# A change to a kernel

A Trainium2 kernel in Tile. Each change is traced through the code before it is run; then its result is given, and at the end why.

## The inputs

From the reference program:

~~~python
D_MODEL = 1024
BATCH = 1
SEQ = 256
DEPTH = 2
CONV_CH = 512
N_HEADS = 8
HEAD_DIM = 64
ATTN_CH = N_HEADS * HEAD_DIM
D_MIX = CONV_CH + ATTN_CH
D_IN = 2 * CONV_CH + 3 * ATTN_CH
CONV_K = 31
GRID_W = 64
WIN_R = 8
WIN_C = 16
Q_CB = 16
N_CB = GRID_W // Q_CB
BAND_C = Q_CB + WIN_C
D_FF = 2816
N_EXPERTS = 8
TOP_K = 2
D_FF_EXPERT = 3584
MOE_BLK = 128
N_DENSE = (DEPTH + 1) // 2
N_MOE = DEPTH // 2
D_PLE = 256
LN_EPS = 1e-5
DEEPNORM_ALPHA = (2.0 * DEPTH) ** 0.25
DEEPNORM_BETA = (8.0 * DEPTH) ** -0.25
CTX_LEN = 256
ATT_HEADS = 8
ATT_KV_HEADS = 2
ATT_HEAD_DIM = 64
ATT_WIDTH = ATT_HEADS * ATT_HEAD_DIM
KV_WIDTH = ATT_KV_HEADS * ATT_HEAD_DIM
WINDOW = 128
BLOCK = 128
ROPE_BASE = 10000.0
M_HEADS = 4
M_HEAD_DIM = 128
M_WIDTH = M_HEADS * M_HEAD_DIM
CONV_K_2 = 5
CHUNK = 128
N_DIR = 2
MIX_WIDTH = ATT_WIDTH + M_WIDTH
EPS = 1e-6
IN_COLS = 2 * ATT_WIDTH + 2 * KV_WIDTH + 5 * M_WIDTH + 2 * N_DIR * M_HEADS
_drawn_inputs = setup_inputs
def setup_inputs(seed=0):
    out = dict(first_inputs(seed))
    for name, value in second_inputs(seed + 1).items():
        if name != "x":
            out[name + "_2"] = value
    return out
def setup_inputs(seed=0):
    import zlib
    import numpy as np
    out = dict(_drawn_inputs(seed))
    spreads = {}
    factors = {'b_in': 4.811,
     'conv_b': 4.771,
     'conv_ln_g': 8.0,
     'conv_ln_b': 8.0,
     'rpb': 8.0,
     'ple_gate_b': 8.0,
     'b_ada_2': 5.401,
     'norm_g_2': 8.0,
     'conv_b_2': 176.654,
     'sink_2': 8.0,
     'head_g_2': 8.0,
     'final_g_2': 23.657}
    for name, (base, spread) in spreads.items():
        noise = np.random.default_rng([zlib.crc32(name.encode()), seed]).standard_normal(out[name].shape)
        drawn = base * np.exp(spread * noise) if base else spread * noise
        out[name] = __import__('jax').numpy.asarray(drawn.astype(out[name].dtype))
    for name, factor in factors.items():
        out[name] = (out[name] * factor).astype(out[name].dtype)
    return out
~~~

## The kernel

This version passes the check below. Parts that the changes do not touch are left out, as marked.

~~~python
import math
from contextlib import ExitStack, contextmanager
import numpy as np
import concourse.bass as bass
import concourse.tile as tile
from concourse import mybir
from concourse.bass import ds
F32 = mybir.dt.float32
F32R = mybir.dt.float32r
BF = mybir.dt.bfloat16
I32 = mybir.dt.int32
AF = mybir.ActivationFunctionType
ALU = mybir.AluOpType
AX = mybir.AxisListType.X
PSUM = bass.MemoryType.PSUM
P = 128
T = 256
D = 1024
DEPTH = 2
ALPHA = (2.0 * DEPTH) ** 0.25
NEG = -1e30
CAPS = [256, 128, 128, 128, 128, 64, 64, 64]
FF = 2816
FE = 3584
NE = 8
# ... lines 26 to 84 left out
        packs.append(np.concatenate(cols, axis=1))
# ... lines 86 to 100 left out
COL_AT = {}
def _columns(inp):
    parts, off = [], 0
    def add(name, v):
        nonlocal off
        parts.append(v)
        COL_AT[name] = off
        off += v.shape[1]
    def vec(name, v):
        add(name, np.ascontiguousarray(np.asarray(v).reshape(-1, P).T))
# ... lines 111 to 132 left out
class Kern:
    def __init__(self, ctx, tc, A, out, dump=None, upto=None):
        self.ctx, self.tc, self.nc, self.A, self.out = ctx, tc, tc.nc, A, out
        self.dump = dump or (lambda *a: None)
        self.upto = upto
        e = ctx.enter_context
        self.cst = e(tc.tile_pool(name="cst", bufs=1))
        self.sm = e(tc.tile_pool(name="sm", bufs=4))
        self.ps = e(tc.tile_pool(name="ps", bufs=1, space=PSUM))
    @contextmanager
    def phase(self, name, nraw, nhl, nx, nrow):
        self.nraw, self.nhl, self.nx, self.nrow = nraw, nhl, nx, nrow
        with self.tc.tile_pool(name="wp" + name, bufs=1) as self.wp, self.tc.tile_pool(name="big" + name, bufs=1) as self.big:
            yield
    def bank(self, tag, name):
        bufs = {"a": 4, "b": 2, "c": 2}[tag]
        return self.ps.tile([P, 512], F32, name=name, tag=tag, bufs=bufs)
    def small(self, shape, name, dt=F32):
        return self.sm.tile(shape, dt, name=name, tag=name)
    def C(self, name):
        which, o, n = CONST_AT[name]
        return (self.const2 if which else self.const)[:, o:o + n]
    def col(self, name, k, n=1):
        o = COL_AT[name] + k
        return self.cols[:, o:o + n]
    def wraw(self, src, k, n, rows=None):
        t = self.wp.tile([P, 2048], F32, name="wraw", tag="wraw", bufs=self.nraw)
        v = t[:, :k * n].rearrange("p (k n) -> p k n", n=n)
        self.nc.sync.dma_start(v, src)
        return v
    def wsplit(self, raw, k, n):
        nc = self.nc
        hi = self.wp.tile([P, 2048], F32R, name="whi", tag="whi", bufs=self.nhl)[:, :k * n].rearrange("p (k n) -> p k n", n=n)
        lo = self.wp.tile([P, 2048], F32R, name="wlo", tag="wlo", bufs=self.nhl)[:, :k * n].rearrange("p (k n) -> p k n", n=n)
        step = max(1, 1024 // n)
        for a in range(0, k, step):
            b = min(k, a + step)
            nc.scalar.activation(hi[:, a:b], raw[:, a:b], AF.Copy)
            nc.vector.tensor_sub(lo[:, a:b], raw[:, a:b], hi[:, a:b])
        return hi, lo
    def wload(self, w2d, k0, kn, c0, n):
        src = w2d[k0 * P:(k0 + kn) * P, c0:c0 + n].rearrange("(k p) n -> p k n", p=P)
        raw = self.wraw(src, kn, n)
        return self.wsplit(raw, kn, n)
    def mm3(self, ps, ahi, alo, bhi, blo, start, stop):
        mm = self.nc.tensor.matmul
        mm(ps, ahi, bhi, start=start, stop=False)
        mm(ps, ahi, blo, start=False, stop=False)
        mm(ps, alo, bhi, start=False, stop=stop)
    def split(self, hi, lo, src, hi_engine="act"):
        if hi_engine == "act":
            self.nc.scalar.activation(hi, src, AF.Copy)
        else:
            self.nc.vector.tensor_copy(hi, src)
        self.nc.vector.tensor_sub(lo, src, hi)
    def rsqrt(self, v, n, name, pool=None):
# ... lines 189 to 191 left out
        else:
            y, t = pool.tile([P, n], F32, name=name + "_y"), pool.tile([P, n], F32, name=name + "_t")
        nc.vector.tensor_scalar(t.bitcast(I32), v.bitcast(I32), 1, None, op0=ALU.logical_shift_right)
        nc.vector.tensor_scalar(y.bitcast(I32), t.bitcast(I32), -1.0, float(0x5F3759DF), op0=ALU.mult, op1=ALU.add)
        for _ in range(3):
# ... lines 197 to 200 left out
    def row(self, v, n=1024):
        t = self.big.tile([P, n], F32, name="row", tag=f"row{n}", bufs=self.nrow if n == 1024 else 1)
        self.nc.gpsimd.dma_start(t, bass.AP(tensor=v.tensor, offset=v.offset, ap=[[0, P], [1, n]]))
        return t
    def setup(self):
        nc, A = self.nc, self.A
        self.x_in = self.xp.tile([P, 2, D], F32, name="xin", tag="z", bufs=2)
        for t in range(2):
            nc.sync.dma_start(self.x_in[:, t], A["x"][0, t * P:(t + 1) * P])
        self.const = self.cst.tile(list(CONST.shape), F32, name="const")
        _, o, n = CONST_AT["ident"]
        nc.scalar.dma_start(self.const[:, o:o + n], A["consts"][:, o:o + n])
        self.cols = self.cst.tile(list(A["cols"].shape), F32, name="cols")
        nc.scalar.dma_start(self.cols, A["cols"])
        nc.scalar.dma_start(self.const[:, n:], A["consts"][:, n:])
        self.wr = self.cst.tile([P, 8, 8], F32, name="wr")
        nc.scalar.dma_start(self.wr, A["w_router"][0].rearrange("(k p) e -> p k e", p=P))
        self.ident = self.C("ident")
        self.ones = self.cst.tile([P, P], F32, name="ones")
        nc.vector.memset(self.ones, 1.0)
        self.om = self.cst.tile([P, P], F32, name="om")
        nc.vector.memset(self.om, 1.0 / 512)
        self.identb = self.cst.tile([P, P], BF, name="identb")
        nc.vector.tensor_copy(self.identb, self.ident)
        self.mb = self.cst.tile([P, 2, P], BF, name="mb")
        nc.vector.tensor_copy(self.mb[:, 0], self.C("m_le"))
        nc.vector.tensor_copy(self.mb[:, 1], self.C("m_ge"))
    def ln_hat(self, z, xhat):
        nc = self.nc
        st = self.small([P, 2, 6], "ln_st")
        for s in range(2):
            nc.vector.bn_stats(st[:, s], z[:, s * 512:(s + 1) * 512])
        mv = self.small([P, 2], "ln_mv")
        nc.vector.bn_aggr(mv, st)
        v = self.small([P, 1], "ln_v")
        nc.vector.tensor_scalar(v, mv[:, 1:2], 1e-5, None, op0=ALU.add)
        r = self.rsqrt(v, 1, "ln")
        nc.vector.tensor_scalar(xhat, z, mv[:, 0:1], r, op0=ALU.subtract, op1=ALU.mult)
    def to_T(self, xhat, gcol, bcol, keep=False):
        nc = self.nc
        hi = self.big.tile([P, 8, T], F32R, name="xhi", tag="xhi", bufs=self.nx)
        lo = self.big.tile([P, 8, T], F32R, name="xlo", tag="xlo", bufs=self.nx)
        full = self.keep_pool.tile([P, 8, T], F32, name="xfull") if keep else None
        for j in range(4):
# ... lines 245 to 249 left out
            f = full[:, 2 * j:2 * j + 2] if keep else self.big.tile([P, 2, T], F32, name="xTf", tag="xTf")
# ... lines 251 to 257 left out
    def affine_rows(self, h, g, b):
        nc = self.nc
        gr, br = self.row(g), self.row(b)
        for t in range(2):
            nc.vector.tensor_mul(h[:, t], h[:, t], gr)
            nc.vector.tensor_add(h[:, t], h[:, t], br)
    def wstat(self, ps, hi, lo, xhi, xlo, kk, k, start, stop, cols):
        mm = self.nc.tensor.matmul
        mm(ps, hi[:, kk, cols], xhi[:, k], start=start, stop=False)
        mm(ps, hi[:, kk, cols], xlo[:, k], start=False, stop=False)
        mm(ps, lo[:, kk, cols], xhi[:, k], start=False, stop=stop)
    def gemm_T(self, w2d, c0, n, xhi, xlo, evict, tag="a"):
        for p0 in range(0, n, 256):
            pn = min(256, n - p0)
            hi, lo = self.wload(w2d, 0, 8, c0 + p0, pn)
            pt = self.bank(tag, "gT")
            for bb in range(pn // P):
                ps = pt[:, bb * 256:(bb + 1) * 256]
                for k in range(8):
                    self.wstat(ps, hi, lo, xhi, xlo, k, k, k == 0, k == 7, slice(bb * P, (bb + 1) * P))
                evict(p0 // P + bb, ps)
    def gemm_tok(self, w2d, c0, n, xhi, xlo, evict, tag="a", K=8):
        pts = [self.bank(tag, "gk") for _ in range(2)]
        per = 2048 // n
# ... lines 282 to 292 left out
    def ln_T(self, z, g, b, gname, bname, keep=False, T_=True):
        for t in range(2):
            self.ln_hat(z[:, t], z[:, t])
        r = (None, None, None)
        if T_:
            r = self.to_T(z, lambda k: self.col(gname, k), lambda k: self.col(bname, k), keep)
        self.affine_rows(z, g, b)
        return r
    def first(self):
        nc, A, tc = self.nc, self.A, self.tc
        h = self.x_in
        hi, lo, _ = self.ln_T(h, A["ln_in_g"], A["ln_in_b"], "ln_in_g", "ln_in_b")
        self.dump("h0", h)
        for i in range(DEPTH):
            mhi, mlo = self.mixer(i, hi, lo)
            z = self.xp.tile([P, 2, D], F32, name="z1", tag="z", bufs=2)
# ... lines 309 to 311 left out
            for n in range(2):
                def ev(t, ps, n=n):
                    nc.vector.tensor_add(z[:, t, n * 512:(n + 1) * 512], ps, h[:, t, n * 512:(n + 1) * 512])
                self.gemm_tok(A["w_out"][i], n * 512, 512, mhi, mlo, ev)
            h = z
            with tc.tile_pool(name=f"route{i}", bufs=1) as self.keep_pool:
# ... lines 318 to 320 left out
            z = self.xp.tile([P, 2, D], F32, name="z2", tag="z", bufs=2)
# ... lines 322 to 332 left out
    def mixer(self, i, hi, lo):
        nc, A, tc = self.nc, self.A, self.tc
        w = A["w_in"][i]
        mhi = self.big.tile([P, 8, T], F32R, name="mhi", tag="xhi", bufs=2)
        mlo = self.big.tile([P, 8, T], F32R, name="mlo", tag="xlo", bufs=2)
        with tc.tile_pool(name=f"mix{i}", bufs=1) as mp:
            bias = mp.tile([P, 2, 8, 128], F32, name="bias")
# ... lines 340 to 343 left out
            sig = mp.tile([P, 4, T], F32, name="sig")
            u = mp.tile([P, 4, T + 30], F32, name="u", tag="u")
            nc.gpsimd.memset(u, 0.0)
            q = mp.tile([P, 4, T], F32, name="q")
            k = mp.tile([P, 4, T], F32, name="k")
            vb = mp.tile([P, 4, 512], F32, name="vb")
            vrow = mp.tile([P, 512], F32, name="vrow")
# ... lines 351 to 357 left out
            y = mp.tile([P, 4, T], F32, name="y")
# ... lines 359 to 370 left out
            v = mp.tile([P, 2, 512], F32, name="v", tag="sig")
# ... lines 372 to 382 left out
            sq = mp.tile([P, 4, T], F32, name="sq", tag="u")
# ... lines 384 to 387 left out
            var = mp.tile([P, T], F32, name="var")
# ... lines 389 to 396 left out
            for jp in range(2):
                s = mp.tile([P, 8, 128], F32, name="s", bufs=2)
# ... lines 399 to 414 left out
                nc.vector.tensor_reduce(mx, s, axis=AX, op=ALU.max, negate=True)
                sums = self.small([P, 8], "asum")
                for h in range(8):
                    nc.scalar.activation(s[:, h], s[:, h], AF.Exp, bias=mx[:, h:h + 1], accum_out=sums[:, h:h + 1])
                nc.vector.reciprocal(sums, sums)
                nc.vector.tensor_mul(s, s, sums[:, :, None].to_broadcast([P, 8, 128]))
                pT = mp.tile([P, 8, P], F32, name="pT")
# ... lines 422 to 433 left out
                for b in range(4):
                    src = po[:, b * P:(b + 1) * P].rearrange("p (j r c) -> p r j c", j=2, r=4)
                    dst = lambda tl: tl[:, 4 + b].rearrange("p (r j c) -> p r j c", r=4, j=4)[:, :, jp * 2:jp * 2 + 2]
                    nc.scalar.activation(dst(mhi), src, AF.Copy)
                    nc.vector.tensor_sub(dst(mlo), src, dst(mhi))
# ... lines 439 to 441 left out
    def ple(self, i, hi, lo, h, z):
        nc, A, tc = self.nc, self.A, self.tc
        with tc.tile_pool(name=f"ple{i}", bufs=1) as pp:
            pt_in = pp.tile([P, 2, 256], F32, name="p_in")
# ... lines 446 to 450 left out
            phi = pp.tile([P, 2, T], F32R, name="phi")
            plo = pp.tile([P, 2, T], F32R, name="plo")
            self.split(phi.rearrange("p k t -> p (k t)"), plo.rearrange("p k t -> p (k t)"), pt)
            e = pp.tile([P, 2, D], F32, name="e")
            gb = self.row(A["ple_gate_b"][i])
            for n in range(2):
                sl = slice(n * 512, (n + 1) * 512)
                def ev(t, ps):
                    nc.vector.tensor_add(e[:, t, sl], ps, gb[:, sl])
                    nc.scalar.activation(e[:, t, sl], e[:, t, sl], AF.Sigmoid)
                self.gemm_tok(A["ple_gate_w"][i], n * 512, 512, hi, lo, ev)
                def ev2(t, ps):
                    nc.vector.tensor_mul(e[:, t, sl], ps, e[:, t, sl])
                    nc.vector.scalar_tensor_tensor(z[:, t, sl], h[:, t, sl], ALPHA, e[:, t, sl],
                                                   op0=ALU.mult, op1=ALU.add)
                self.gemm_tok(A["ple_w"][i], n * 512, 512, phi, plo, ev2, K=2)
    def ffn_pass(self, pool, w1, w3, w2, hi, lo, nff, evict):
        nc = self.nc
        acc = [[self.bank("a", "acc") for _ in range(2)] for _ in range(2)]
        nchunk = nff // 256
        prev = None
        def down(c, ghi, glo, b0):
            whi, wlo = self.wsplit(self.wraw(w2(c * 2, 2), 2, 1024), 2, 1024)
            for kk in range(2):
                f = c * 2 + kk
                for t in range(2):
                    for n in range(2):
                        self.mm3(acc[t][n], ghi[:, b0 + kk, t * P:(t + 1) * P], glo[:, b0 + kk, t * P:(t + 1) * P],
                                 whi[:, kk, n * 512:(n + 1) * 512], wlo[:, kk, n * 512:(n + 1) * 512],
                                 start=(f == 0), stop=(f == nff // P - 1))
        for c in range(nchunk):
            ws = [self.wsplit(self.wraw(w(c * 256, 256), 8, 256), 8, 256) for w in (w1, w3)]
            if c % 2 == 0:
                ghi = pool.tile([P, 4, T], F32R, name="ghi", bufs=2)
                glo = pool.tile([P, 4, T], F32R, name="glo", bufs=2)
            for bb in range(2):
                b = c % 2 * 2 + bb
                pt = self.bank("b", "hps")
                for m in range(2):
                    for k in range(8):
                        wh, wl = ws[m]
                        self.wstat(pt[:, m * 256:(m + 1) * 256], wh, wl, hi, lo, k, k, k == 0, k == 7,
                                   slice(bb * P, (bb + 1) * P))
                s = pool.tile([P, T], F32, name="silu", bufs=2)
                nc.scalar.activation(s, pt[:, :256], AF.Silu)
                g = pool.tile([P, T], F32, name="gg", bufs=2)
                nc.vector.tensor_mul(g, s, pt[:, 256:])
                self.split(ghi[:, b], glo[:, b], g)
            if prev is not None:
                down(*prev)
            prev = (c, ghi, glo, c % 2 * 2)
        down(*prev)
        for t in range(2):
            for n in range(2):
                evict(t, n, acc[t][n])
    def ffn(self, hi, lo, z):
        nc, A = self.nc, self.A
        with self.tc.tile_pool(name="ffn", bufs=1) as pool:
            def up(w):
                return lambda c0, n: w[0][:, c0:c0 + n].rearrange("(k p) n -> p k n", p=P)
            def w2(f, kn):
                return A["ffn_w2"][0][f * P:(f + kn) * P].rearrange("(k p) n -> p k n", p=P)
            def ev(t, n, ps):
                sl = slice(n * 512, (n + 1) * 512)
                nc.vector.tensor_add(z[:, t, sl], z[:, t, sl], ps)
            self.ffn_pass(pool, up(A["ffn_w1"]), up(A["ffn_w3"]), w2, hi, lo, FF, ev)
    def router(self, full):
        nc = self.nc
        rt = self.keep_pool
        lg = rt.tile([P, 2, 8], F32, name="lg")
# ... lines 521 to 525 left out
        V = nc.vector
        lt8 = self.C("lt8").rearrange("p (a b) -> p a b", a=8)
        eid = self.C("eid")
        c1 = rt.tile([P, 2, 8, 8], F32, name="c1")
        c2 = rt.tile([P, 2, 8, 8], F32, name="c2")
        rank = rt.tile([P, 2, 8], F32, name="rank")
# ... lines 532 to 538 left out
        sel = rt.tile([P, 2, 8], F32, name="sel")
        V.tensor_scalar(sel, rank, 1.0, None, op0=ALU.is_le)
        pt = self.bank("c", "ppos")
        mm = nc.tensor.matmul
        before = self.C("before")
# ... lines 544 to 548 left out
        place = rt.tile([P, 2, 8], F32, name="place")
        V.scalar_tensor_tensor(place, pt[:, :16].rearrange("p (t e) -> p t e", t=2), 1.0, sel, op0=ALU.add, op1=ALU.mult)
        cnt = rt.tile([P, 8], F32, name="cnt")
        V.tensor_copy(cnt, pt[:, 16:24])
        d1 = rt.tile([P, 8, 8], F32, name="d1")
        d2 = rt.tile([P, 8, 8], F32, name="d2")
# ... lines 555 to 559 left out
        at = rt.tile([P, 8], F32, name="at")
        V.tensor_reduce(at, d1, axis=AX, op=ALU.add)
        oh = rt.tile([P, 8, 8], F32, name="oh")
        V.tensor_tensor(oh, at[:, None, :].to_broadcast([P, 8, 8]), eid[:, :, None].to_broadcast([P, 8, 8]), op=ALU.is_equal)
        V.tensor_mul(d1, oh, eid[:, None, :].to_broadcast([P, 8, 8]))
        ordf = rt.tile([P, 8], F32, name="ordf")
        V.tensor_reduce(ordf, d1, axis=AX, op=ALU.add)
        ordi = rt.tile([P, 8], I32, name="ordi")
# ... lines 568 to 570 left out
        cs = rt.tile([P, 8], F32, name="cs")
        V.tensor_reduce(cs, d2, axis=AX, op=ALU.add)
        V.tensor_sub(cs, cs, self.C("caps"))
        ovf = rt.tile([P, 1], F32, name="ovf")
        V.tensor_reduce(ovf, cs, axis=AX, op=ALU.max)
        V.tensor_scalar(ovf, ovf, 0.0, None, op0=ALU.max)
        self.ovi = self.cst.tile([P, 1], I32, name="ovi")
        V.tensor_copy(self.ovi, ovf)
        v1 = rt.tile([P, 2], F32, name="v1")
        V.tensor_reduce(v1, lg, axis=AX, op=ALU.max)
        m1 = rt.tile([P, 2, 8], F32, name="m1")
        m2 = rt.tile([P, 2, 8], F32, name="m2")
        V.tensor_scalar(m1, rank, 0.0, None, op0=ALU.is_equal)
        V.tensor_scalar(m2, rank, 1.0, None, op0=ALU.is_equal)
        lm = rt.tile([P, 2, 8], F32, name="lm")
        V.tensor_mul(lm, lg, m2)
        v2 = rt.tile([P, 2], F32, name="v2")
# ... lines 588 to 596 left out
        self.place = self.cst.tile([P, 2, 8], F32, name="places")
        self.gate = self.cst.tile([P, 2, 8], F32, name="gates")
# ... lines 599 to 606 left out
    def moe(self, _, h, z):
        nc, A, tc = self.nc, self.A, self.tc
        self.h, self.z = h, z
        with tc.tile_pool(name="moe", bufs=1) as mp:
            self.mp = mp
            for p in range(8):
                self.expert(p, 0, CAPS[p])
            ov = nc.values_load(self.ovi[0:1, 0:1], min_val=0, max_val=256)
            with tc.If(ov > 0):
                for p in (1, 2, 5, 6):
                    self.expert(p, CAPS[p], 128)
    def w_up(self, name, p, c0, n, k0=0, kn=8):
        w = self.A[name][0]
        return w[ds(self.ex[p], 1), k0 * P:(k0 + kn) * P, c0:c0 + n].rearrange("o (k p) n -> p (o k) n", p=P)
    def w_down(self, p, f, kn):
        return self.A["moe_w2"][0][ds(self.ex[p], 1), f * P:(f + kn) * P].rearrange("o (k p) n -> p (o k) n", p=P)
    def gather(self, p, s0, cap):
        nc, mp = self.nc, self.mp
        wide = max(cap, P)
        oh = mp.tile([P, 2, 256], F32, name="oh", bufs=2)[:, :, :wide]
        iota = self.C("iota2") if cap == 64 else self.C("iota")[:, s0:s0 + cap]
        for t in range(2):
            nc.vector.tensor_scalar(oh[:, t], iota, self.place[:, t, p:p + 1], None, op0=ALU.is_equal)
        if cap == 64:
            xs = mp.tile([P, 8, 64], F32, name="xs", bufs=2)
        else:
            xh = self.big.tile([P, 8, T], F32R, name="xeh", tag="xhi", bufs=2)[:, :, :cap]
            xl = self.big.tile([P, 8, T], F32R, name="xel", tag="xlo", bufs=2)[:, :, :cap]
        per = 512 // cap
        for j in range(8 // per):
            pt = self.bank("c", "pg")
            for jj in range(per):
                k = j * per + jj
                for t in range(2):
                    nc.tensor.matmul(pt[:, jj * cap:(jj + 1) * cap], self.h[:, t, k * P:(k + 1) * P], oh[:, t, :cap],
                                     start=(t == 0), stop=(t == 1))
            v = pt.rearrange("p (k s) -> p k s", s=cap)
            sl = slice(j * per, (j + 1) * per)
            if cap == 64:
                nc.scalar.activation(xs[:, sl], v, AF.Copy)
            else:
                nc.scalar.activation(xh[:, sl], v, AF.Copy)
                nc.vector.tensor_sub(xl[:, sl], v, xh[:, sl])
        ohT = mp.tile([P, 2, T], F32, name="ohT", bufs=2)
        gs = mp.tile([P, 2], F32, name="gs", bufs=2)
        pt = self.bank("c", "pgT")
        for s in range(wide // P):
            for t in range(2):
                nc.tensor.transpose(pt[:, s * 256 + t * P:s * 256 + (t + 1) * P], oh[:, t, s * P:(s + 1) * P], self.ident)
        nc.scalar.activation(ohT[:, :wide // P], pt[:, :wide * 2].rearrange("p (s t) -> p s t", t=T), AF.Copy)
        pt = self.bank("c", "pgs")
        for s in range(wide // P):
            for t in range(2):
                nc.tensor.matmul(pt[:, s:s + 1], oh[:, t, s * P:(s + 1) * P], self.gate[:, t, p:p + 1], start=(t == 0), stop=(t == 1))
        nc.vector.tensor_copy(gs[:, :wide // P], pt[:, :wide // P])
        return ((xs,) if cap == 64 else (xh, xl)), ohT, gs
    def add_z(self, t, n, ps):
        sl = slice(n * 512, (n + 1) * 512)
        self.nc.vector.tensor_add(self.z[:, t, sl], self.z[:, t, sl], ps)
    def expert(self, p, s0, cap):
        nc, mp = self.nc, self.mp
        x, ohT, gs = self.gather(p, s0, cap)
        mm = nc.tensor.matmul
        if cap == 256:
            yg = [mp.tile([P, D], F32, name="yg", tag="ygs", bufs=2) for _ in range(2)]
            def ev(s, n, ps):
                nc.scalar.activation(yg[s][:, n * 512:(n + 1) * 512], ps, AF.Copy, scale=gs[:, s:s + 1])
            self.ffn_pass(mp, lambda c0, n: self.w_up("moe_w1", p, c0, n), lambda c0, n: self.w_up("moe_w3", p, c0, n),
                          lambda f, kn: self.w_down(p, f, kn), x[0], x[1], FE, ev)
            for t in range(2):
                for n in range(2):
                    pt = self.bank("c", "pz")
                    for s in range(2):
                        mm(pt, ohT[:, s, t * P:(t + 1) * P], yg[s][:, n * 512:(n + 1) * 512], start=(s == 0), stop=(s == 1))
                    self.add_z(t, n, pt)
            return
        small = cap == 64
        ys = [self.bank("b", "y") for _ in range(1 if small else 2)]
        prev = None
        nchunk = FE // 512
        def down(c, g):
            pt = self.bank("c", "ptg")
            if small:
                for b in range(4):
                    nc.tensor.transpose(pt[:, b * 64:(b + 1) * 64], g[64:, b * P:(b + 1) * P], self.ident[64:, 64:])
                gT = mp.tile([P, 4, 64], F32, name="gT", bufs=2)
                nc.scalar.activation(gT, pt[:, :256].rearrange("p (b s) -> p b s", b=4), AF.Copy)
            else:
                for b in range(4):
                    nc.tensor.transpose(pt[:, b * P:(b + 1) * P], g[:, b * P:(b + 1) * P], self.ident)
                ghi = mp.tile([P, 4, P], F32R, name="eghi", tag="ghi", bufs=2)
                glo = mp.tile([P, 4, P], F32R, name="eglo", tag="glo", bufs=2)
                self.split(ghi.rearrange("p a b -> p (a b)"), glo.rearrange("p a b -> p (a b)"), pt)
            for k0 in (0, 2):
                raw = self.wraw(self.w_down(p, c * 4 + k0, 2), 2, 1024)
                if not small:
                    whi, wlo = self.wsplit(raw, 2, 1024)
                for kk in range(2):
                    f = c * 4 + k0 + kk
                    st, sp = f == 0, f == FE // P - 1
                    for n in range(2):
                        cs = slice(n * 512, (n + 1) * 512)
                        if small:
                            mm(ys[0][n * 64:(n + 1) * 64], gT[:, k0 + kk], raw[:, kk, cs], start=st, stop=sp)
                        else:
                            self.mm3(ys[n], ghi[:, k0 + kk], glo[:, k0 + kk], whi[:, kk, cs], wlo[:, kk, cs], st, sp)
        for c in range(nchunk):
            g = mp.tile([P, 512], F32, name="eg", bufs=2)
            s = mp.tile([P, 512], F32, name="es", bufs=2)
            if small:
                pt = self.bank("a", "h13")
                for kh in range(2):
                    ws = [self.wraw(self.w_up(w, p, c * 512, 512, kh * 4, 4), 4, 512) for w in ("moe_w1", "moe_w3")]
                    for kk in range(4):
                        k = kh * 4 + kk
# ... lines 722 to 725 left out
            else:
                hs = []
                for w in ("moe_w1", "moe_w3"):
                    pt = self.bank("a", "h")
                    hs.append(pt)
                    for kh in range(2):
                        raw = self.wraw(self.w_up(w, p, c * 512, 512, kh * 4, 4), 4, 512)
                        whi, wlo = self.wsplit(raw, 4, 512)
                        for kk in range(4):
                            k = kh * 4 + kk
                            self.mm3(pt, x[0][:, k], x[1][:, k], whi[:, kk], wlo[:, kk], k == 0, k == 7)
                nc.scalar.activation(s, hs[0], AF.Silu)
                nc.vector.tensor_mul(g, s, hs[1])
            if prev is not None:
                down(*prev)
            prev = (c, g)
        down(*prev)
        yg = mp.tile([P, 2, 512], F32, name="ygs", tag="ygs", bufs=2)
        if small:
            nc.scalar.activation(yg[:, 0], ys[0], AF.Copy, scale=gs[:, 0:1])
        else:
            for n in range(2):
                nc.scalar.activation(yg[:, n], ys[n], AF.Copy, scale=gs[:, 0:1])
        for t in range(2):
            for n in range(2):
                pt = self.bank("c", "pz")
                if small:
                    mm(pt, ohT[n * 64:(n + 1) * 64, 0, t * P:(t + 1) * P], yg[n * 64:(n + 1) * 64, 0], start=True, stop=True)
                else:
                    mm(pt, ohT[:, 0, t * P:(t + 1) * P], yg[:, n], start=True, stop=True)
                self.add_z(t, n, pt)
    def second_setup(self):
        nc, A = self.nc, self.A
        self.const2 = self.c2.tile(list(CONST2.shape), F32, name="const2")
        nc.scalar.dma_start(self.const2, A["consts2"])
        self.mp_ = self.c2.tile([P, 2, P], BF, name="mpos")
        nc.vector.tensor_scalar(self.mp_, self.mb, -1.0, None, op0=ALU.mult)
        self.sinkr = self.c2.tile([P, 2, 8], F32, name="sinkr")
        v = A["sink_2"]
        nc.scalar.dma_start(self.sinkr, bass.AP(tensor=v.tensor, offset=v.offset, ap=[[0, P], [8, 2], [1, 8]]))
    def ada(self, l):
        nc, A = self.nc, self.A
        if l == 0:
            self.scp = self.c2.tile([P, 8, 32], F32, name="scp")
# ... lines 770 to 773 left out
        mods = self.c2.tile([P, 2, 24], F32, name=f"mods{l}")
        for ch in range(6):
# ... lines 776 to 782 left out
            row = self.big.tile([P, 512], F32, name="adarow", tag="adarow")
# ... lines 784 to 793 left out
    def rms_hat(self, x, out):
        nc = self.nc
        ss = self.small([P, 2], "rss")
        for t in range(2):
            nc.scalar.activation(out[:, t], x[:, t], AF.Square, accum_out=ss[:, t:t + 1])
        nc.vector.tensor_scalar(ss, ss, 1.0 / D, 1e-6, op0=ALU.mult, op1=ALU.add)
        r = self.rsqrt(ss, 2, "rms")
        for t in range(2):
            nc.vector.tensor_scalar(out[:, t], x[:, t], r[:, t:t + 1], None, op0=ALU.mult)
    def att_weights(self, l, c0, half):
# ... lines 804 to 806 left out
        t = self.wp.tile([P, 2048], F32, name="wraw", tag="wraw", bufs=self.nraw)
# ... lines 808 to 810 left out
        hi = self.wp.tile([P, 2048], F32R, name="whi", tag="whi", bufs=self.nhl)
        lo = self.wp.tile([P, 2048], F32R, name="wlo", tag="wlo", bufs=self.nhl)
# ... lines 813 to 816 left out
        return hi.rearrange("p (k n) -> p k n", k=8), lo.rearrange("p (k n) -> p k n", k=8)
    def gemm_att(self, l, c0, xhi, xlo, evict):
        for half in range(2):
            hi, lo = self.att_weights(l, c0, half)
            pt = self.bank("a", "gA")
            for g2 in range(2):
                ps = pt[:, g2 * 256:(g2 + 1) * 256]
                for k in range(8):
                    self.wstat(ps, hi, lo, xhi, xlo, k, k, k == 0, k == 7, slice(g2 * P, (g2 + 1) * P))
                evict(half * 2 + g2, ps)
    def hybrid(self, l, s, xt, pool, full):
        nc, A, V, S = self.nc, self.A, self.nc.vector, self.nc.scalar
        w = A["w_in_2"][l]
        mods = self.mods[l]
        xh = self.big.tile([P, 2 * D], F32, name="xh2", tag="z", bufs=2).rearrange("p (t d) -> p t d", t=2)
        self.rms_hat(xt, xh)
        hi, lo, _ = self.to_T(xh, lambda k: mods[:, s, 8 + k:9 + k], lambda k: mods[:, s, k:k + 1])
        nm = "xc"[s]
        wgr = pool.tile([P, 8, 16], F32, name="wgr")
        nc.gpsimd.dma_start(wgr, w[:, 3840:3856].rearrange("(k p) n -> p k n", p=P))
        wg = [self.wp.tile([P, 2048], F32R, name=n, tag=n, bufs=self.nhl)[:, :1024].rearrange("p (k n) -> p k n", k=8)
# ... lines 838 to 849 left out
        ir = pool.tile([36, T], F32, name="ir")
        fr = pool.tile([36, T], F32, name="fr")
# ... lines 852 to 854 left out
        qk = pool.tile([P, 8, T], F32, name="qk")
        def ev_qk(b, ps):
            up = pool.tile([P, T + 4], F32, name="up", bufs=2)
            nc.gpsimd.memset(up[:, 0:2], 0.0)
            nc.gpsimd.memset(up[:, T + 2:], 0.0)
            S.activation(up[:, 2:2 + T], ps, AF.Copy)
            cw = lambda j: self.col(f"conv_w_2{l}", b * 5 + j)
            V.tensor_scalar(qk[:, b], up[:, 0:T], cw(0), None, op0=ALU.mult)
            for j in range(1, 5):
                V.scalar_tensor_tensor(qk[:, b], up[:, j:j + T], cw(j), qk[:, b], op0=ALU.mult, op1=ALU.add)
            S.activation(qk[:, b], qk[:, b], AF.Silu, bias=self.col(f"conv_b_2{l}", b))
        self.gemm_T(w, 1280, 1024, hi, lo, ev_qk)
        ve = pool.tile([P, 2, 4, 129], F32, name="ve")
# ... lines 868 to 870 left out
        kT = self.keys[l, s] = self.c2.tile([P, T], F32, name=f"kT{l}{s}") if s else pool.tile([P, T], F32, name="kT")
        vt = self.vals[l, s] = self.c2.tile([P, 2, P], F32, name=f"vt{l}{s}") if s else pool.tile([P, 2, P], F32, name="vt")
        vT = pool.tile([P, T], F32, name="vT")
        def rope(dst, src, cos, sin):
            pr = self.bank("c", "prope")
            nc.tensor.matmul(pr[:, :T], self.C("perm"), src, start=True, stop=True)
            t2 = pool.tile([P, T], F32, name="rt2")
            V.tensor_mul(t2, pr[:, :T], self.C(sin))
            V.tensor_mul(dst, src, self.C(cos))
            V.tensor_add(dst, dst, t2)
        def ev_kv(b, ps):
# ... lines 882 to 889 left out
            else:
                kr = pool.tile([P, T], F32, name="qraw", bufs=2)
# ... lines 892 to 894 left out
        if full:
            qT = pool.tile([P, 4, T], F32, name="qT")
            def ev_q(g, ps):
                if s:
                    V.tensor_scalar(qT[:, g], ps, 0.125, None, op0=ALU.mult)
                else:
                    qr = pool.tile([P, T], F32, name="qraw", bufs=2)
                    S.activation(qr, ps, AF.Copy)
                    rope(qT[:, g], qr, "cosq", "sinq")
            self.gemm_att(l, 0, hi, lo, ev_q)
            az = pool.tile([P, 4, T], F32, name="az")
            self.gemm_att(l, 768, hi, lo, lambda g, ps: S.activation(az[:, g], ps, AF.Silu))
            so = pool.tile([P, 2, 512], F32, name="so")
            self.gemm_tok(w, 2816, 512, hi, lo, lambda t, ps: S.activation(so[:, t], ps, AF.Sigmoid))
            sz = pool.tile([P, 2, 512], F32, name="sz")
            hgr = self.row(A["head_g_2"][l], 512)
            def ev_z(t, ps):
                S.activation(sz[:, t], ps, AF.Silu)
                V.tensor_mul(sz[:, t], sz[:, t], hgr)
# ... lines 914 to 917 left out
        mhi = self.big.tile([P, 8, T], F32R, name="mhi2", tag="xhi", bufs=self.nx)
        mlo = self.big.tile([P, 8, T], F32R, name="mlo2", tag="xlo", bufs=self.nx)
# ... lines 920 to 926 left out
        gr = self.big.tile([P, D], F32, name="gater", tag="row1024", bufs=self.nrow)
        for hh in range(2):
            pgb = self.bank("c", "pgb")
            for kk in range(4):
                k = hh * 4 + kk
                dg = self.sm.tile([P, P], F32, name="dg", bufs=2)
# ... lines 933 to 936 left out
        for n in range(2):
            pts = [self.bank("a", "po2") for _ in range(2)]
            for part in (1, 0):
                t_ = self.wp.tile([P, 2048], F32, name="wraw", tag="wraw", bufs=self.nraw)
# ... lines 941 to 955 left out
            for t in range(2):
                sl = slice(n * 512, (n + 1) * 512)
                tmp = pool.tile([P, 512], F32, name="otmp", tag="p512", bufs=3)
# ... lines 959 to 961 left out
    def gate_rows(self, pool, ir, fr, l, s):
        nc, V, S = self.nc, self.nc.vector, self.nc.scalar
        rw = lambda n: pool.tile([36, T], F32, name="r_" + n)
# ... lines 965 to 968 left out
        mc = pool.tile([36, 3], F32, name="r_mc")
        dl = pool.tile([36, 2], F32, name="r_dl")
# ... lines 971 to 978 left out
        def vw(t, d, c):
            r = slice(32 * d, 32 * d + 4)
            v = t[r, c * P:(c + 1) * P]
            return v[:, ::-1] if d else v
# ... lines 983 to 998 left out
        if s == 1:
            mf = self.mfin[l] = self.c2.tile([36, 1], F32, name=f"mfin{l}")
# ... lines 1001 to 1011 left out
        cols = pool.tile([P, 8, 36], F32, name="gcols")
        V.tensor_copy(cols, pc[:, :288].rearrange("p (q n) -> p q n", q=8))
        kd = 0 if s == 0 else 1
        dg = pool.tile([36, 36], F32, name="dg36")
# ... lines 1016 to 1018 left out
        dec = pool.tile([P, 36], F32, name="dec")
        V.tensor_copy(dec, pd[:, :36])
        return M, cols, dec
    def mlstm(self, pool, qk, ve, st, l, s, full):
# ... lines 1023 to 1027 left out
        if s:
            Ct = self.Ct[l] = self.c2.tile([P, 8, 129], F32, name=f"Ct{l}")
# ... lines 1030 to 1032 left out
        hs = pool.tile([P, 2, 4, P], F32, name="hs") if full else None
        ST, kt = {}, {}
        for c in range(2):
# ... lines 1036 to 1043 left out
            kt[c] = pool.tile([P, 4, P], F32, name="kt", bufs=2)
            S.activation(kt[c], pk.rearrange("p (h d) -> p h d", h=4), AF.Copy, scale=ks)
        for k in range(2):
            for d in range(2):
# ... lines 1048 to 1050 left out
                if full:
# ... lines 1052 to 1055 left out
                    AT = pool.tile([P, 512], F32, name="AT", tag="p512", bufs=3).rearrange("p (h t) -> p h t", h=4)
# ... lines 1057 to 1059 left out
                    for hp in range(2):
# ... lines 1061 to 1064 left out
                        if inter:
# ... lines 1066 to 1069 left out
                            ie = pool.tile([P, 2, 129], F32, name="ie", bufs=2)
# ... lines 1071 to 1088 left out
                for hp in range(2):
                    pc = self.bank("c", "pC")
                    for j in range(2):
                        h = hp * 2 + j
                        kw = pool.tile([P, P], F32, name="kw", bufs=2)
# ... lines 1094 to 1103 left out
    def mpost(self, pool, hs, so, sz, mhi, mlo):
        nc, V, S = self.nc, self.nc.vector, self.nc.scalar
        hm = hs.rearrange("p c h d -> p c (h d)")
        jk = pool.tile([P, P], F32, name="jk")
        ss = pool.tile([P, 8], F32, name="mss")
# ... lines 1109 to 1123 left out
    def attend(self, pool, l, qT, srcs, window, az, mhi, mlo):
# ... lines 1125 to 1127 left out
        W = nk * 256
        for n in range(2):
            qs = slice(n * P, (n + 1) * P)
            po = self.bank("b", "po3")
            for gh in range(2):
                pT = self.big.tile([P, 2 * D], F32, name="pT2", tag="z", bufs=2)[:, :4 * W].rearrange(
                    "p (k v g q) -> p k v g q", k=2 * nk, v=2, g=2)
                for g2 in range(2):
                    for kv in range(2):
# ... lines 1137 to 1149 left out
                        p = pool.tile([P, 512], F32, name="prob", tag="p512", bufs=3)[:, :W]
# ... lines 1151 to 1168 left out
            at = pool.tile([P, 512], F32, name="att", tag="p512", bufs=3).rearrange("p (g q) -> p g q", g=4)
            V.tensor_mul(at, po.rearrange("p (g q) -> p g q", g=4), az[:, :, qs])
            self.split(mhi[:, :4, qs], mlo[:, :4, qs], at)
    def second(self, x):
        nc, A, tc, V = self.nc, self.A, self.tc, self.nc.vector
# ... lines 1174 to 1178 left out
        ctx = self.xp.tile([P, 2, D], F32, name="ctxt", tag="z", bufs=2)
        for t in range(2):
            nc.scalar.dma_start(ctx[:, t], A["ctx_2"][0, t * P:(t + 1) * P])
        for l in range(2):
            with tc.tile_pool(name=f"ctx{l}", bufs=1) as pool:
# ... lines 1184 to 1186 left out
        for l in range(2):
            with tc.tile_pool(name=f"lat{l}", bufs=1) as pool:
                self.hybrid(l, 0, x, pool, True)
            self.dump(f"x{l}", x)
        xo = self.big.tile([P, 2 * D], F32, name="xo", tag="z", bufs=2).rearrange("p (t d) -> p t d", t=2)
# ... lines 1192 to 1196 left out
def build(ctx, tc, A, out, dump=None, upto=None):
    K = Kern(ctx, tc, A, out, dump, upto)
    K.xp = ctx.enter_context(tc.tile_pool(name="xp", bufs=1))
    K.setup()
    with K.phase("1", 4, 3, 2, 2):
        h = K.first()
    if upto:
        return K
    with tc.tile_pool(name="c2", bufs=1) as K.c2, K.phase("2", 3, 2, 1, 1):
        K.second(h)
    return K
def build_second(ctx, tc, A, out, dump=None, upto=None):
    K = Kern(ctx, tc, A, out, dump, upto)
    K.xp = ctx.enter_context(tc.tile_pool(name="xp", bufs=1))
    K.setup()
    x = K.xp.tile([P, 2, D], F32, name="xs", tag="z", bufs=2)
    for t in range(2):
        tc.nc.scalar.dma_start(x[:, t], A["xin"][t * P:(t + 1) * P])
    with tc.tile_pool(name="c2", bufs=1) as K.c2, K.phase("2", 3, 2, 1, 1):
        K.second(x)
    return K
_DIRECT = ["x", "p", "ln_in_g", "ln_in_b", "w_in", "b_in", "w_out", "b_out", "ln1_g", "ln1_b", "ffn_w1", "ffn_w3", "ffn_w2",
           "w_router", "moe_w1", "moe_w3", "moe_w2", "ple_w", "ple_gate_w", "ple_gate_b", "ln2_g", "ln2_b", "ctx_2",
           "w_ada_2", "w_in_2", "sink_2", "head_g_2", "w_out_2", "final_g_2"]
def _layout(inputs):
    arrays = {n: np.ascontiguousarray(inputs[n]) for n in _DIRECT}
    dr, dc = _rpb_index()
    g = np.asarray(inputs["rpb"])[:, :, dr, dc]
    arrays["rpbg"] = np.ascontiguousarray(g.transpose(0, 2, 3, 1, 4, 5).reshape(DEPTH, P, 2, 8, P))
    arrays["cols"] = _columns(inputs)
    arrays["consts"] = CONST
    arrays["consts2"] = CONST2
    return arrays
def kernel(**inputs):
# ... lines 1231 to 1233 left out
    arrays, A = {}, {}
    for name, a in _layout(inputs).items():
        arrays[f"in_{name}"] = a
        A[name] = nc.dram_tensor(f"in_{name}", a.shape, mybir.dt.from_np(a.dtype), kind="ExternalInput").ap()
    out = nc.dram_tensor("out_0", (1, T, D), F32, kind="ExternalOutput").ap()
# ... lines 1239 to 1243 left out
~~~

## The check

Each version is built for the chip and then run in the instruction-level simulator with its race detector on. The run must end, and the outputs must be finite and agree with the reference within bounds. A version can fail by a data race, a semaphore race, a deadlock, NaN or inf, wrong values, a read of memory that it has not written, or a refusal by the build. The simulator fills memory that was never written with NaN and refuses most reads of bytes that still belong to an earlier tile. Tile gives a tile its slot at its first write; tiles of one tag take their slots in the order in which the code first writes them, while other ready work may be reordered; a deadlock over slots is found when the kernel is built.

## Change 1, to the kernel above

~~~diff
--- before.py
+++ after.py
@@ -469,22 +469,20 @@
         acc = [[self.bank("a", "acc") for _ in range(2)] for _ in range(2)]
         nchunk = nff // 256
         prev = None
-        def down(c, ghi, glo, b0):
+        def down(c, ghi, glo):
             whi, wlo = self.wsplit(self.wraw(w2(c * 2, 2), 2, 1024), 2, 1024)
             for kk in range(2):
                 f = c * 2 + kk
                 for t in range(2):
                     for n in range(2):
-                        self.mm3(acc[t][n], ghi[:, b0 + kk, t * P:(t + 1) * P], glo[:, b0 + kk, t * P:(t + 1) * P],
+                        self.mm3(acc[t][n], ghi[:, kk, t * P:(t + 1) * P], glo[:, kk, t * P:(t + 1) * P],
                                  whi[:, kk, n * 512:(n + 1) * 512], wlo[:, kk, n * 512:(n + 1) * 512],
                                  start=(f == 0), stop=(f == nff // P - 1))
         for c in range(nchunk):
             ws = [self.wsplit(self.wraw(w(c * 256, 256), 8, 256), 8, 256) for w in (w1, w3)]
-            if c % 2 == 0:
-                ghi = pool.tile([P, 4, T], F32R, name="ghi", bufs=2)
-                glo = pool.tile([P, 4, T], F32R, name="glo", bufs=2)
+            ghi = pool.tile([P, 2, T], F32R, name="ghi", bufs=2)
+            glo = pool.tile([P, 2, T], F32R, name="glo", bufs=2)
             for bb in range(2):
-                b = c % 2 * 2 + bb
                 pt = self.bank("b", "hps")
                 for m in range(2):
                     for k in range(8):
@@ -495,10 +493,11 @@
                 nc.scalar.activation(s, pt[:, :256], AF.Silu)
                 g = pool.tile([P, T], F32, name="gg", bufs=2)
                 nc.vector.tensor_mul(g, s, pt[:, 256:])
-                self.split(ghi[:, b], glo[:, b], g)
+                self.split(ghi[:, bb], glo[:, bb], g)
             if prev is not None:
                 down(*prev)
-            prev = (c, ghi, glo, c % 2 * 2)
+            prev = (c, ghi, glo)
+            yield
         down(*prev)
         for t in range(2):
             for n in range(2):
@@ -513,7 +512,8 @@
             def ev(t, n, ps):
                 sl = slice(n * 512, (n + 1) * 512)
                 nc.vector.tensor_add(z[:, t, sl], z[:, t, sl], ps)
-            self.ffn_pass(pool, up(A["ffn_w1"]), up(A["ffn_w3"]), w2, hi, lo, FF, ev)
+            for _ in self.ffn_pass(pool, up(A["ffn_w1"]), up(A["ffn_w3"]), w2, hi, lo, FF, ev):
+                pass
     def router(self, full):
         nc = self.nc
         rt = self.keep_pool
@@ -609,12 +609,40 @@
         self.h, self.z = h, z
         with tc.tile_pool(name="moe", bufs=1) as mp:
             self.mp = mp
-            for p in range(8):
-                self.expert(p, 0, CAPS[p])
+            self.moe_main()
             ov = nc.values_load(self.ovi[0:1, 0:1], min_val=0, max_val=256)
             with tc.If(ov > 0):
                 for p in (1, 2, 5, 6):
-                    self.expert(p, CAPS[p], 128)
+                    for _ in self.expert(p, CAPS[p], 128, self.gather(p, CAPS[p], 128)):
+                        pass
+    def moe_main(self):
+        big = self.expert(0, 0, CAPS[0], self.gather(0, 0, CAPS[0]))
+        small = [p for p in range(8) if CAPS[p] == 64]
+        mid = [p for p in range(8) if CAPS[p] == 128]
+        ready = {p: self.gather(p, 0, 64) for p in small[:1]}
+        n = 0
+        def smalls():
+            for i, p in enumerate(small):
+                for c, _ in enumerate(self.expert(p, 0, 64, ready.pop(p))):
+                    if c == 4 and i + 1 < len(small):
+                        ready[small[i + 1]] = self.gather(small[i + 1], 0, 64)
+                    yield
+        side = smalls()
+        steps_b, steps_s = FE // 256 + 1, (FE // 512 + 1) * len(small)
+        done = 0
+        for i in range(steps_b):
+            next(big, None)
+            while done < (i + 1) * steps_s // steps_b:
+                next(side, None)
+                done += 1
+        for g in (big, side):
+            for _ in g:
+                pass
+        ready = {mid[0]: self.gather(mid[0], 0, 128)}
+        for i, p in enumerate(mid):
+            for c, _ in enumerate(self.expert(p, 0, 128, ready.pop(p))):
+                if c == 4 and i + 1 < len(mid):
+                    ready[mid[i + 1]] = self.gather(mid[i + 1], 0, 128)
     def w_up(self, name, p, c0, n, k0=0, kn=8):
         w = self.A[name][0]
         return w[ds(self.ex[p], 1), k0 * P:(k0 + kn) * P, c0:c0 + n].rearrange("o (k p) n -> p (o k) n", p=P)
@@ -647,8 +675,8 @@
             else:
                 nc.scalar.activation(xh[:, sl], v, AF.Copy)
                 nc.vector.tensor_sub(xl[:, sl], v, xh[:, sl])
-        ohT = mp.tile([P, 2, T], F32, name="ohT", bufs=2)
-        gs = mp.tile([P, 2], F32, name="gs", bufs=2)
+        ohT = mp.tile([P, 2, T], F32, name="ohT", bufs=3)
+        gs = mp.tile([P, 2], F32, name="gs", bufs=4)
         pt = self.bank("c", "pgT")
         for s in range(wide // P):
             for t in range(2):
@@ -663,16 +691,18 @@
     def add_z(self, t, n, ps):
         sl = slice(n * 512, (n + 1) * 512)
         self.nc.vector.tensor_add(self.z[:, t, sl], self.z[:, t, sl], ps)
-    def expert(self, p, s0, cap):
+    def expert(self, p, s0, cap, ready):
         nc, mp = self.nc, self.mp
-        x, ohT, gs = self.gather(p, s0, cap)
+        x, ohT, gs = ready
         mm = nc.tensor.matmul
         if cap == 256:
-            yg = [mp.tile([P, D], F32, name="yg", tag="ygs", bufs=2) for _ in range(2)]
+            yg = []
             def ev(s, n, ps):
+                if n == 0:
+                    yg.append(mp.tile([P, D], F32, name="yg", tag="ygs", bufs=3))
                 nc.scalar.activation(yg[s][:, n * 512:(n + 1) * 512], ps, AF.Copy, scale=gs[:, s:s + 1])
-            self.ffn_pass(mp, lambda c0, n: self.w_up("moe_w1", p, c0, n), lambda c0, n: self.w_up("moe_w3", p, c0, n),
-                          lambda f, kn: self.w_down(p, f, kn), x[0], x[1], FE, ev)
+            yield from self.ffn_pass(mp, lambda c0, n: self.w_up("moe_w1", p, c0, n), lambda c0, n: self.w_up("moe_w3", p, c0, n),
+                                     lambda f, kn: self.w_down(p, f, kn), x[0], x[1], FE, ev)
             for t in range(2):
                 for n in range(2):
                     pt = self.bank("c", "pz")
@@ -714,7 +744,7 @@
             g = mp.tile([P, 512], F32, name="eg", bufs=2)
             s = mp.tile([P, 512], F32, name="es", bufs=2)
             if small:
-                pt = self.bank("a", "h13")
+                pt = self.bank("c", "h13")
                 for kh in range(2):
                     ws = [self.wraw(self.w_up(w, p, c * 512, 512, kh * 4, 4), 4, 512) for w in ("moe_w1", "moe_w3")]
                     for kk in range(4):
@@ -739,8 +769,9 @@
             if prev is not None:
                 down(*prev)
             prev = (c, g)
+            yield
         down(*prev)
-        yg = mp.tile([P, 2, 512], F32, name="ygs", tag="ygs", bufs=2)
+        yg = mp.tile([P, 2, 512], F32, name="ygs", tag="ygs", bufs=3)
         if small:
             nc.scalar.activation(yg[:, 0], ys[0], AF.Copy, scale=gs[:, 0:1])
         else:
~~~

### Trace

1. Hunks in order.
 - `ffn_pass.down` drops `b0`. `ghi`/`glo` become `[P, 2, T]`, bufs 2, one pair per chunk, indexed by `bb`/`kk`. A `yield` ends each chunk.
 - `ffn` drains the generator.
 - `moe` calls `moe_main`, and the If block drains an `expert` generator fed by a `gather`.
 - `moe_main` interleaves expert 0 with experts 5, 6, 7, then runs 1 to 4 with one gather ahead.
 - `ohT` goes to bufs 3 and `gs` to bufs 4.
 - `expert` takes `ready`. The big `yg` is made in `ev`, and tag `ygs` goes to bufs 3.
 - `h13` moves from PSUM tag a to c. `expert` yields per chunk.

2. `ghi` indexing. Chunk 0 writes `ghi[:, 0]` and `ghi[:, 1]` of tile 0, with `prev = (0, ghi, glo)`. Chunk 1 writes tile 1, then `down(0, ...)` reads `ghi[:, kk]` of tile 0 with f = 0, 1. Chunk 2 needs a third tile; tile 0's last reader is the `down` of step 1, so two slots hold. The last call is `down(13)`, f = 26, 27, and `nff // P - 1` = 27 gives stop. For `ffn`, 2816/256 = 11 chunks, the last f is 21, and 22 - 1 = 21. The old offset `b0` chose the same block data, so the values match.

3. Does every generator reach its end? In `ffn`, `for _ in self.ffn_pass(...): pass` runs past the last yield, so `down(*prev)` and the evictions are emitted. For the big expert, `yield from` gives 14 yields. `steps_b = 3584 // 256 + 1 = 15`, so the 15th `next(big, None)` emits `down(13)`, the evictions and the `pz` part, and StopIteration is absorbed. The small side has `steps_s = (7 + 1) * 3 = 24`. Each expert yields 7 times and its tail runs together with the next expert's first chunk: 21 yields, then one finishing call. The 24 calls suffice, and the two drain loops would catch any remainder. In the mid loop and the If block, `for` drains fully.

4. Is `ready` filled before each `pop`? It starts with key 5. `c == 4` for expert 5 adds 6; `c == 4` for 6 adds 7. Seven yields reach c = 6, so c = 4 always occurs. The closure reads the name `ready`, later rebound to `{1: ...}`, but only after `side` is exhausted. The mid list is [1, 2, 3, 4], with 2, 3, 4 added likewise. All eight experts run exactly once, and the leftover `n = 0` is harmless.

5. Interleaving trips: i = 0 gives `24 // 15 = 1` small step; i = 1 gives 48 // 15 = 3 in total, i = 7 gives 12, i = 14 gives 24. The big step always comes first.

6. PSUM tag a, four banks. `acc` holds all four from `down(0)` (big step 1) to the eviction in step 14. Would any other a-tile be requested in between? `h13` would have been, but it now reads `self.bank("c", "h13")`; `gather` uses c. The mid `h` tiles come after big has drained. Four for four.

7. PSUM tag b, two banks. `hps` is written, read by Silu and `tensor_mul`, and done within a `bb` trip. `y` is first written in the small expert's `down(0)` and held across yields until the final activation. Peak in code order: one `y` plus one `hps` = 2. Does the second `hps` wait on `y`? It needs the first `hps` released, whose readers precede it in code. `y` is longer-lived than later `hps` tiles, so this rests on slots coming from whatever is free at first write rather than by fixed rotation. The stated rule, a slot at first write, fits that. `y` of expert 6 is first written after expert 5's `yg` activation, so two `y` tiles never overlap. Mid experts hold two `y` banks, with no `hps` live by then.

8. PSUM tag c, two banks. No c-tile spans a yield: `h13` is consumed in its own chunk before `down(prev)` opens `ptg`. The consuming lines 722 to 725 are left out but untouched by the diff. `pg`, `pgT`, `pgs` and `pz` are each evacuated in sequence. The gather at `c == 4` runs between steps, when no c-bank is live.

9. Can two tags deadlock against each other? Take the earliest unissued instruction in code order. Everything it depends on is issued, its tag's earlier tiles already have slots, and later ones do not. If code-order liveness never exceeds bufs, its slot comes free. That leaves the SBUF counts:
 - `xs`: current and next small, 2 of 2.
 - `ohT`: expert 0, current, next = 3 of 3; 7's is first written during 6, when 5's last reader is past.
 - `gs`: 3 of 4.
 - `oh`: dies inside each gather, 2 slots.
 - `eg`: current and prev, 2 of 2.
 - `gT`: one at a time; `wraw`: two live in an upper step, four slots.
 - `whi`: two for `ws`, one for `down`, three slots, none held over a yield.
 - `ygs`: two in big's tail, one in a small tail, 3.

10. Tag `xhi`/`xlo`, 2 slots. Expert 0 holds one; the smalls use `xs`. Mid holds current and next = 2. Could the layer's `hi`/`lo` still be live? `ple` writes `z` outright through `scalar_tensor_tensor`, so it has to precede the `add_z` calls, and `moe(self, _, h, z)` ignores its first argument. The caller's lines are partly left out; nothing printed keeps a third tile alive. In the If block each gather is followed by its own expert, with one live.

11. Big `yg`: `evict` runs (t, n) = (0,0), (0,1), (1,0), (1,1). `n == 0` appends before `yg[s]` is indexed, for s = 0 and then 1. Both halves of each are written before the `pz` matmuls read them.

12. `has_written`: interleaved groups sit in distinct banks: `acc` in a, `hps`/`y` in b, `h13` in c. `y`'s two groups lie on partitions 0-63 and 64-127, separate quadrants; the Trainium skill's PSUM page scopes a start's clearing to bank × written quadrants. The two `m` groups in `hps` run one after the other.

13. `z` sums: small tails now add before the big tail. Each `add_z` is a read-modify-write on VectorE of a tracked tile, so none is lost; only fp32 rounding order shifts. Expert registers `self.ex[p]` do not depend on expert order.

14. Space per partition in the moe pool: `ghi`/`glo` fall from 4 × 4096 to 4 × 2048, saving 8192; `ygs` adds 4096, `ohT` 2048, `gs` two small slots. Net is lower. New operands keep their engines: ScalarE and VectorE read PSUM bank c as they read bank a.

15. Weighing: no fault was met. The riskiest new access is the small expert's `y` bank held in two-slot tag b while `hps` tiles cycle through it; it closes on `bufs = {"a": 4, "b": 2, "c": 2}` with a peak of two and slots given at first write. The remaining doubt is a slot or liveness surprise in the left-out caller, which would appear as a deadlock. The forecast is a pass.

Verdict before the run: it passes the check (chance of passing: 85 in 100).

### Result

The version passed the check.

## Why change 1 passed

A near version deadlocked:

~~~text
DeadlockException: Deadlock detected!
Tile ctxt_16670 (needed by I-16671, InstDMACopy from kernel.py::1210) is waiting for a slot of tag 'z' of pool 'xp' (bufs=2); all of that tag's slots are held by z1_4256, z2_4661.
Tile oh_8998 (needed by I-8999, InstTensorScalarPtr from kernel.py::657) is waiting for a slot of tag 'oh' (without tag= or offset=, a tile's tag is its name) of pool 'moe' (bufs=2); all of that tag's slots are held by oh_5610, oh_8333.
Tile xs_5613 (needed by I-5631, InstActivation from kernel.py::674) is waiting for a slot of tag 'xs' (without tag= or offset=, a tile's tag is its name) of pool 'moe' (bufs=2); all of that tag's slots are held by xs_4921, xs_4953.
[cut]
~~~

From that version to this one:

~~~diff
--- before.py
+++ after.py
@@ -620,11 +620,11 @@
         small = [p for p in range(8) if CAPS[p] == 64]
         mid = [p for p in range(8) if CAPS[p] == 128]
-        ready = {p: self.gather(p, 0, 64) for p in small[:2]}
+        ready = {p: self.gather(p, 0, 64) for p in small[:1]}
         n = 0
         def smalls():
             for i, p in enumerate(small):
                 for c, _ in enumerate(self.expert(p, 0, 64, ready.pop(p))):
-                    if c == 3 and i + 2 < len(small):
-                        ready[small[i + 2]] = self.gather(small[i + 2], 0, 64)
+                    if c == 4 and i + 1 < len(small):
+                        ready[small[i + 1]] = self.gather(small[i + 1], 0, 64)
                     yield
         side = smalls()
@@ -697,6 +697,8 @@
         mm = nc.tensor.matmul
         if cap == 256:
-            yg = [mp.tile([P, D], F32, name="yg", tag="ygs", bufs=2) for _ in range(2)]
+            yg = []
             def ev(s, n, ps):
+                if n == 0:
+                    yg.append(mp.tile([P, D], F32, name="yg", tag="ygs", bufs=3))
                 nc.scalar.activation(yg[s][:, n * 512:(n + 1) * 512], ps, AF.Copy, scale=gs[:, s:s + 1])
             yield from self.ffn_pass(mp, lambda c0, n: self.w_up("moe_w1", p, c0, n), lambda c0, n: self.w_up("moe_w3", p, c0, n),
@@ -770,5 +772,5 @@
             yield
         down(*prev)
-        yg = mp.tile([P, 2, 512], F32, name="ygs", tag="ygs", bufs=2)
+        yg = mp.tile([P, 2, 512], F32, name="ygs", tag="ygs", bufs=3)
         if small:
             nc.scalar.activation(yg[:, 0], ys[0], AF.Copy, scale=gs[:, 0:1])
~~~

The change could most easily have broken at the look-ahead gathers of the 64-row experts. `xs` has `bufs=2` and is read by the expert's upper matmuls until its last chunk. `ready = {p: self.gather(p, 0, 64) for p in small[:1]}` together with `if c == 4 and i + 1 < len(small)` keeps only the running expert's tile and the next one alive, two for two.

The near version gathered experts 5 and 6 at the start and 7 at `c == 3` of expert 5. That makes a third `xs` while 5 still has chunks 4 to 6 to read. The message names it: `xs_5613` waits, with both slots held by `xs_4921` and `xs_4953`. The slot can be freed only by matmuls that the code places after that gather. The `oh` and `z` waits likely follow from it. By count, `ohT` would also have needed four slots of three (experts 0, 5, 6, 7), though the printed part of the message does not show that.

The deciding rule comes from the checker's stated slot rule and the message: a tile waits at its first write until a holder is released, so where tiles live at once, in code order, exceed `bufs`, it deadlocks if a holder's release depends on work held up behind that write. The build finds the deadlock, so nothing reaches a chip.

The trace in hindsight. Step 9 decided it, with "`xs`: current and next small, 2 of 2", supported by step 4's recount of the gathers. Recounted: 14 big yields; 21 small yields plus one finishing call, 22 within the 24; `ghi`/`glo` save 8192 bytes. By i = 13 the side has had 22 calls, so the small tails end before big's tail and `ygs` peaks at two, within its three slots. Step 7's doubt about `y` and `hps` sharing tag b is settled for the build by the pass. Step 10 rested on the partly left-out caller and step 8 on left-out lines 722 to 725; the pass settles both for the build.

To carry over. When gathers are issued ahead of the expert that uses them, count for each tag the tiles still to be read in code order at the moment the new one is first written, and compare that with `bufs`.
